# Build the Winograd B-side sums of the FFN input product straight from the transposed tiles in PSUM, and spread that work over the output projection

A Trainium2 kernel in raw Bass, reviewed for correctness before it was run.

## The reference

~~~python
import jax, jax.numpy as jnp
from jax import lax
import numpy as np
D_MODEL = 1024
BATCH = 1
SEQ = 1024
DEPTH = 1
CHUNK = 64
N_LEFT_CHUNKS = 8
BAND_CHUNKS = N_LEFT_CHUNKS + 1
BAND = BAND_CHUNKS * CHUNK
LEFT_PAD = N_LEFT_CHUNKS * CHUNK
MIX_WIDTH = D_MODEL
CONV_WIDTH = MIX_WIDTH // 2
ATTN_WIDTH = MIX_WIDTH - CONV_WIDTH
HEAD_DIM = 64
N_HEADS = ATTN_WIDTH // HEAD_DIM
CONV_GROUPS = 8
CONV_K = 3
REL_CLIP = 128
D_FF = -(-8 * D_MODEL // (3 * 256)) * 256
PROJ_WIDTH = 3 * CONV_WIDTH + 3 * ATTN_WIDTH
EPS = 1e-6
NEG_INF = -1e30
kernel_name = "hybrid_shortconv_chunkattn_sandwich_trunk"
def rms_norm(x, g):
    xf = x.astype(jnp.float32)
    y = xf * lax.rsqrt(jnp.mean(xf * xf, axis=-1, keepdims=True) + EPS)
    return (y * g.astype(jnp.float32)).astype(x.dtype)
def group_rms_norm(y, g, n_groups):
    b, s, w = y.shape
    yf = y.astype(jnp.float32).reshape(b, s, n_groups, w // n_groups)
    yf = yf * lax.rsqrt(jnp.mean(yf * yf, axis=-1, keepdims=True) + EPS)
    return (yf.reshape(b, s, w) * g.astype(jnp.float32)).astype(y.dtype)
def short_gated_conv(h, b_gate, c_gate, w_conv):
    s = h.shape[1]
    u = c_gate * h
    up = jnp.pad(u, ((0, 0), (CONV_K - 1, 0), (0, 0)))
    out = up[:, 0:s] * w_conv[:, 0]
    for k in range(1, CONV_K):
        out = out + up[:, k:k + s] * w_conv[:, k]
    return b_gate * out
def chunked_band_attention(q, k, v, rel_bias):
    b, s, _ = q.shape
    nc = s // CHUNK
    qc = q.reshape(b, nc, CHUNK, N_HEADS, HEAD_DIM) * (HEAD_DIM ** -0.5)
    kp = jnp.pad(k, ((0, 0), (LEFT_PAD, 0), (0, 0))).reshape(b, nc + N_LEFT_CHUNKS, CHUNK, N_HEADS, HEAD_DIM)
    vp = jnp.pad(v, ((0, 0), (LEFT_PAD, 0), (0, 0))).reshape(b, nc + N_LEFT_CHUNKS, CHUNK, N_HEADS, HEAD_DIM)
    kb = jnp.concatenate([kp[:, o:o + nc] for o in range(BAND_CHUNKS)], axis=2)
    vb = jnp.concatenate([vp[:, o:o + nc] for o in range(BAND_CHUNKS)], axis=2)
    scores = jnp.einsum('bcqhd,bckhd->bhcqk', qc, kb).astype(jnp.float32)
    qi = jnp.arange(CHUNK)[:, None]
    kj = jnp.arange(BAND)[None, :]
    rel_idx = jnp.clip(qi - kj + LEFT_PAD, -REL_CLIP, REL_CLIP) + REL_CLIP
    bias = rel_bias.astype(jnp.float32)[:, rel_idx]
    key_pos = jnp.arange(nc)[:, None] * CHUNK - LEFT_PAD + jnp.arange(BAND)[None, :]
    valid = key_pos >= 0
    scores = jnp.where(valid[None, None, :, None, :], scores + bias[None, :, None], NEG_INF)
    p = jax.nn.softmax(scores, axis=-1).astype(v.dtype)
    o = jnp.einsum('bhcqk,bckhd->bcqhd', p, vb)
    return o.reshape(b, s, ATTN_WIDTH)
def setup_inputs(seed: int = 0) -> dict:
    key = jax.random.key(seed)
    ks = jax.random.split(key, 14)
    f32 = jnp.float32
    def gain(k, n):
        return 1.0 + 0.1 * jax.random.normal(k, (DEPTH, n), f32)
    return {
        "x": jax.random.normal(ks[0], (BATCH, SEQ, D_MODEL), f32),
        "w_in": jax.random.normal(ks[1], (DEPTH, D_MODEL, PROJ_WIDTH), f32) * D_MODEL ** -0.5,
        "w_conv": jax.random.normal(ks[2], (DEPTH, CONV_WIDTH, CONV_K), f32) * CONV_K ** -0.5,
        "rel_bias": 0.5 * jax.random.normal(ks[3], (DEPTH, N_HEADS, 2 * REL_CLIP + 1), f32),
        "g_conv_out": gain(ks[4], CONV_WIDTH),
        "g_attn_out": gain(ks[5], ATTN_WIDTH),
        "w_out": jax.random.normal(ks[6], (DEPTH, MIX_WIDTH, D_MODEL), f32) * MIX_WIDTH ** -0.5,
        "g_pre_mix": gain(ks[7], D_MODEL),
        "g_post_mix": gain(ks[8], D_MODEL),
        "g_pre_ffn": gain(ks[9], D_MODEL),
        "g_post_ffn": gain(ks[10], D_MODEL),
        "w_ffn_in": jax.random.normal(ks[11], (DEPTH, D_MODEL, 2 * D_FF), f32) * D_MODEL ** -0.5,
        "w_ffn_out": jax.random.normal(ks[12], (DEPTH, D_FF, D_MODEL), f32) * D_FF ** -0.5,
    }
def reference(x, w_in, w_conv, rel_bias, g_conv_out, g_attn_out, w_out,
              g_pre_mix, g_post_mix, g_pre_ffn, g_post_ffn, w_ffn_in, w_ffn_out):
    for l in range(DEPTH):
        h = rms_norm(x, g_pre_mix[l])
        proj = jnp.einsum('bsd,dp->bsp', h, w_in[l])
        hc, bg, cg, q, k, v = jnp.split(proj, 6, axis=-1)
        y_conv = short_gated_conv(hc, bg, cg, w_conv[l])
        y_attn = chunked_band_attention(q, k, v, rel_bias[l])
        y = jnp.concatenate([group_rms_norm(y_conv, g_conv_out[l], CONV_GROUPS),
                             group_rms_norm(y_attn, g_attn_out[l], N_HEADS)], axis=-1)
        y = jnp.einsum('bsm,md->bsd', y, w_out[l])
        x = x + rms_norm(y, g_post_mix[l])
        h = rms_norm(x, g_pre_ffn[l])
        gate, up = jnp.split(jnp.einsum('bsd,df->bsf', h, w_ffn_in[l]), 2, axis=-1)
        f = jnp.einsum('bsf,fd->bsd', jax.nn.silu(gate) * up, w_ffn_out[l])
        x = x + rms_norm(f, g_post_ffn[l])
    return x
_drawn_inputs = setup_inputs
def setup_inputs(seed=0):
    import zlib
    import numpy as np
    out = dict(_drawn_inputs(seed))
    spreads = {}
    factors = {}
    for name, (base, spread) in spreads.items():
        noise = np.random.default_rng([zlib.crc32(name.encode()), seed]).standard_normal(out[name].shape)
        drawn = base * np.exp(spread * noise) if base else spread * noise
        out[name] = __import__('jax').numpy.asarray(drawn.astype(out[name].dtype))
    for name, factor in factors.items():
        out[name] = (out[name] * factor).astype(out[name].dtype)
    return out
~~~

## The kernel before

This version passed the check below.

Parts that the change does not touch are left out, as marked.

~~~python
from contextlib import ExitStack, contextmanager
import concourse.bass as bass
from concourse import mybir
F32 = mybir.dt.float32
F32R = mybir.dt.float32r
I32 = mybir.dt.int32
ALU = mybir.AluOpType
ACT = mybir.ActivationFunctionType
P = 128
EPS = 1e-6
NEG = -1e30
class Chain:
    def __init__(self, engine, sem):
        self.engine, self.sem, self.count, self.base = engine, sem, 0, 0
    def __call__(self, instruction):
        instruction.then_inc(self.sem, 1)
        self.count += 1
        self.engine.wait_ge(self.sem, self.base + self.count)
    @contextmanager
    def loop(self, i, rounds, per_round):
        before = self.count
        self.base = i * per_round
# ... lines 23 to 26 left out
def trunk_layer(nc, x, w_in, w_conv, rel_bias, g_conv_out, g_attn_out, w_out, g_pre_mix, g_post_mix,
                g_pre_ffn, g_post_ffn, w_ffn_in, w_ffn_out, out):
    _, SEQ, D = x.shape
    _, CONV, TAPS = w_conv.shape
    _, HEADS, REL = rel_bias.shape
    ATTN = g_attn_out.shape[1]
    FF = w_ffn_out.shape[1]
    HD = ATTN // HEADS
    CLIP = (REL - 1) // 2
    CHUNK = 64
    LEFT = 8 * CHUNK
    NT = SEQ // P
    KT = D // P
    PAIRS = HEADS // 2
    UNITS = 2 * NT
    BAND = LEFT + P
    STEPS = NT + 1
    HALF = SEQ // 2
    NF = FF // P
    assert CONV // P == PAIRS and NT == 8 and KT == 8 and HD == 64 and D == SEQ == 1024 and NF == 22
    OUT0 = 6 * PAIRS
    PASSES = [(0, 1, 2), (3, 4, 5), (6, 7)]
    ROWS = [0, 1, 2, 4, 5, 6, 7, 3] + [3, 7, 6, 0, 1, 2, 4, 5] + [5, 4, 2, 3, 7, 6, 0, 1]
    LOAD = list(range(8)) + [7, 6, 5] + list(range(8, 13)) + [12, 11, 10] + list(range(13, 18))
    AGAIN = 6
    FIN0 = OUT0 + max(LOAD) + 1
    NOUT = len(PASSES) * KT
    OPS = 7
    PLAIN = 2
    ROUNDS = NF - PLAIN
    SPILLED = 16
# ... lines 58 to 62 left out
    KEPT = NF - 18
# ... lines 64 to 68 left out
    x2_d = nc.dram_tensor("x2_scratch", [SEQ, D], F32, kind="Internal").ap()
    act_d = nc.dram_tensor("act_scratch", [SPILLED * P, SEQ], F32, kind="Internal").ap()
    ERW = BAND + P - 1
    ext_d = nc.dram_tensor("bias_scratch", [HEADS, ERW], F32, kind="Internal").ap()
    ctx = ExitStack()
    with ctx:
        def sb(name, shape, dt=F32):
            return ctx.enter_context(nc.sbuf_tensor(name, shape, dt))
        def sem(name):
            return ctx.enter_context(nc.semaphore(name))
# ... lines 79 to 81 left out
        with nc.sbuf_tensor("arena", [P, NF * SEQ], F32) as arena:
# ... lines 83 to 107 left out
        psum = ctx.enter_context(nc.psum_tensor("psum", [P, 4 * 1024], F32))
        PP = [psum[:, n * 1024:(n + 1) * 1024] for n in range(4)]
        def row(n, width=SEQ, at=0):
            return arena[:, n * SEQ + at:n * SEQ + at + width]
        yT = 0
        BIAS = 8
        QN, KN, VN, V = 13, 14, 15, 18
        CV, CU, CR = 19, 20, 21
        cu = row(CU, SEQ + TAPS - 1)
        q_parts, k_parts = [[ws[:, slot, part, :] for part in range(2)] for slot in (2, 3)]
        bias = arena[:, BIAS * SEQ:BIAS * SEQ + HEADS * BAND]
        s_sb = [misc[:, n * BAND:(n + 1) * BAND] for n in range(2)] + [row(n, BAND) for n in (16, 17)]
        pT = [misc[:, (2 + n) * BAND:(3 + n) * BAND] for n in range(2)]
        turned = misc[:, :].rearrange("p (h b) -> p h b", b=BAND)
        ext = row(CR, ERW)[0:HEADS, :]
        relb = row(CU, REL)[0:HEADS, :]
        JUNK = CV
        GPRE = VN
        YS, XS, EVEN, ODD = (16, 19, 12), (13, 14, 17, 18), 20, 21
        GPM, GPF = [misc[:, n * SEQ:(n + 1) * SEQ] for n in range(2)]
        junk_out = misc[:, 2 * SEQ:2 * SEQ + 512].bitcast(mybir.dt.bfloat16)
        T14, T32 = 0, 8
        even_h, odd_h = [[hT[:, part, :, :].rearrange("p k (m e s) -> p k m e s", e=2, s=P)[:, :, :, e, :]
                          for part in range(2)] for e in range(2)]
        t14 = [arena_r[:, T14 * SEQ:(T14 + KT) * SEQ].rearrange("p (k m a s) -> p k m a s", k=KT, a=2, s=P)[:, :, :, part, :]
               for part in range(2)]
        t32 = arena_r[:, T32 * SEQ:(T32 + 8) * SEQ].rearrange("p (b a k c) -> p b a k c", b=2, a=2, k=KT)
        def b_operand(i, part, k):
            if i == 0:
                return even_h[part][:, k]
            if i == 1:
                return t32[:, :, part, 4 + k, :]
            if i == 2:
                return t32[:, :, part, k, :]
            if i == 3:
                return even_h[part][:, 4 + k]
            if i == 4:
                return t14[part][:, k]
            if i == 5:
                return t14[part][:, 4 + k]
            return odd_h[part][:, 4 + k]
        def w_op(i):
            both = ws[:, ffn_slot(i // 2), i % 2, :]
            return both[:, 0:512], both[:, 512:1024]
        u2, u3, c22, s11, s4 = [misc[:, n * 512:(n + 1) * 512] for n in range(5)]
        s1, s2 = [o_raw[:, 4 * n:4 * n + 4, :].rearrange("p i c -> p (i c)") for n in range(2)]
        a11, a12, a21, a22 = [raw[:, gu, at:at + 512] for gu in range(2) for at in (0, 512)]
        s3 = a21
        w_raw = (a11, s2, s3, a12, s1, a22, s4)
        BANK = [psum[:, n * 512:(n + 1) * 512] for n in range(4)]
        def blocks(ap):
            return ap.rearrange("p (m s) -> p m s", s=P)
        def act_half(n, e):
            return row(n).rearrange("p (m e s) -> p m e s", e=2, s=P)[:, :, e, :]
        sil = [misc[:, n * SEQ:(n + 1) * SEQ] for n in range(2)]
        a3 = arena[:, :].rearrange("p (f s) -> p f s", s=SEQ)
        x2t = [a3[:, 2 * n:2 * n + 2, 0:HALF] for n in range(4)]
        yt = [a3[:, 8 + 2 * n:10 + 2 * n, 0:HALF] for n in range(4)]
        hflat = hT[:, :, :, :].rearrange("p a k s -> p (a k s)")
        def banks_for_h(n):
            if n < NT:
                return {5: (1536, 1024), 7: (2560, 1024)}.get(n, (1024 * (n % 3), 512) if n < 4 else (0, 512))
            return {0: (2048, 512), 1: (2048, 512), 2: (2048, 512), 3: (0, 512), 4: (1024, 512),
                    5: (512, 1024), 6: (2560, 1024), 7: (512, 1024)}[n - NT]
        def h_psum(n, half):
            at, step = banks_for_h(n)
            return psum[:, at + half * step:at + half * step + 512]
        def h_parts(part, n):
            at, step = banks_for_h(n)
            to = hT[:, part, :, n % NT * P:(n % NT + 1) * P]
# ... lines 178 to 191 left out
        def mix_slot(c):
            return c % (4 if c // KT == 2 else 2)
        def a_slot(a, width, phase):
            if phase == "mix" and width <= 256:
                return tuple(ws[:, 3, a // 2, at:at + width] for at in (a % 2 * 512, a % 2 * 512 + 256))
# ... lines 197 to 239 left out
        conv_factors = sem("conv_factors")
        conv_rs = sem("conv_rs")
        conv_stat = sem("conv_stat")
        conv_var = sem("conv_var")
        o_var = sem("o_var")
        o_rs = sem("o_rs")
        y_rs = sem("y_rs")
        x2_rs = sem("x2_rs")
        pool_seq = sem("pool_seq")
        conv_norm = sem("conv_norm")
        oT_psum = sem("oT_psum")
        oT_read = sem("oT_read")
        t_made = sem("t_made")
        t_hi = sem("t_hi")
        t_lo = sem("t_lo")
        s_made = sem("s_made")
        prod = sem("prod")
        p1_copied = sem("p1_copied")
        u2_made = sem("u2_made")
        u3_made = sem("u3_made")
        c22_made = sem("c22_made")
        c21_made = sem("c21_made")
        c12_made = sem("c12_made")
        sil1_done = sem("sil1_done")
        sil2_done = sem("sil2_done")
# ... lines 265 to 293 left out
        OUT_AT = 768
# ... lines 295 to 300 left out
        LAST = PAIRS - 1
        FILLS = {False: [(1, 2, 3)] + [(1, 1, 1, 1, 1)] * 7 + [(0, 1, 1, 1, 4)],
                 True: [(1, 1, 1)] + [(0, 1, 1, 1, 0)] * 5 + [(0, 1, 0, 1, 0)] * 3}
        STATS_AT, NORMS_AT = (5, 0), ((7, 1), (8, 0))
        @block.sync
        def _(sp):
# ... lines 307 to 313 left out
            def load_x(i):
                sp.dma_start(row(XS[i % 4]), x_d[i * P:(i + 1) * P, :]).then_inc(xr_landed[i % 4], 16)
            X_AFTER = {12: 4, 13: 5, 14: 6, 17: 7}
            o_hc, o_bg, o_cg, o_q, o_k, o_v = [CONV * n for n in range(6)]
# ... lines 318 to 371 left out
            for part in range(2):
                sp.wait_ge(out_ready, NT + part)
                sp.dma_start(out_d[(NT - 1) * P:NT * P, part * HALF:(part + 1) * HALF], yt[3][:, part]
                             ).then_inc(last_stored, 16)
# ... lines 376 to 488 left out
        def _(pe):
            mm = nc.tensor.matmul
            tr = nc.tensor.transpose
            def transpose_h(n, src):
                pe.wait_ge(h_ready, n + 1)
                for k in range(KT):
                    to = h_psum(n, k // 4)[:, k % 4 * P:(k % 4 + 1) * P]
                    last = tr(to, row(src)[:, k * P:(k + 1) * P], ident[:, :])
                last.then_inc(hT_psum, 1)
            def project(slot, k, pair, columns=((0, HALF), (HALF, SEQ)), signal=True):
                w = [ws[:, slot, part, k * P:(k + 1) * P] for part in range(2)]
                for wp, hp in ((0, 0), (0, 1), (1, 0)):
# ... lines 501 to 634 left out
            def out_pair(i):
                return i % 4 if i < 6 else i - 4
            def down(slot, a, tiles, pairs, width, phase, first, last_k, done, signal=True):
                hi, lo = a_slot(a, width, phase)
                for n, tile in enumerate(tiles):
# ... lines 640 to 642 left out
                    for part, (ap, wp) in enumerate(((hi, 0), (hi, 1), (lo, 0))):
                        for half in range(2):
                            last = mm(pair[:, half * 512:(half + 1) * 512], ap[:, tile * P:(tile + 1) * P],
                                      ws[:, slot, wp, half * 512:(half + 1) * 512],
                                      start=(first is not None and part == 0), stop=(last_k and part == 2))
                    if last_k and n < len(tiles) - 1:
                        last.then_inc(done, 1)
                if signal:
                    last.then_inc(chunk_used, 1)
                return last
            pe.wait_ge(unit_free, PAIRS * UNITS + 1)
            before = {10: 0, 12: 1, 13: 2, 19: 3, 21: 4, 23: 5}
            for c in range(len(PASSES) * KT):
                p, m = c // KT, c % KT
                tiles = PASSES[p]
                if c in before:
                    i = before[c]
                    pe.wait_ge(y_copied, 3 if i < 3 else 6)
                    if i in (1, 2, 5):
                        pe.wait_ge(hT_done, NT + i)
                    transpose_h(NT + i, YS[i % 3])
                if c == 2:
                    for half in range(2):
                        pe.wait_ge(half_free[half], OUT0 - 3)
                    transpose_o(PAIRS, 3)
                if c == 3:
                    pe.wait_ge(oT_read, PAIRS)
                    pe.wait_ge(conv_sq, PAIRS)
                    conv_stats(PP[3]).then_inc(conv_stat, 1)
                if c == 6:
                    pe.wait_ge(conv_rs, PAIRS)
                    conv_norms(PP[3], 0, NT).then_inc(conv_norm, 1)
                pe.wait_ge(w_split, OUT0 + LOAD[c] + 1)
                pe.wait_ge(a_split, c + 1)
                def begin(n, p=p):
                    if p == 1 and n == 0:
                        pe.wait_ge(mix_done, 1)
                    if p == 1 and n >= 1:
                        pe.wait_ge(y_copied, n)
                    if p == 2 and n == 0:
                        pe.wait_ge(hT_done, NT + 3)
                    if p == 2 and n == 1:
                        pe.wait_ge(y_copied, 4)
                down(out_slot(c), mix_slot(c), range(len(tiles)), [out_pair(i) for i in tiles], len(tiles) * P, "mix",
                     begin if m == 0 else None, m == KT - 1, y_psum)
            def first_tiles(c, at, end):
                if at == 0:
                    pe.wait_ge(w_split, FIN0 + c + 1)
                for k in range(KT):
                    project(ffn_slot(c), k, c, ((at, end),), end == SEQ)
            pe.wait_ge(hT_done, NT + 4)
            first_tiles(0, 0, HALF)
            first_tiles(1, 0, HALF)
            pe.wait_ge(y_copied, NT)
            first_tiles(2, 0, HALF)
            transpose_h(NT + 6, YS[6 % 3])
            first_tiles(3, 0, HALF)
            transpose_h(NT + 7, YS[7 % 3])
            pe.wait_ge(hT_done, NT + 7)
            first_tiles(2, HALF, 6 * P)
            pe.wait_ge(hT_done, 2 * NT)
            for c in range(4):
                first_tiles(c, 6 * P if c == 2 else HALF, SEQ)
            def multiply(n, i, free=()):
                pe.wait_ge(w_split, n * OPS + OP0 + i + 1)
                for done, value in free:
                    pe.wait_ge(done, value)
                hi, lo = w_op(i)
                bank = BANK[(0, 1, 2, 0, 3, 2, 3)[i]]
                fresh_bank = i not in (3, 6)
                for k in range(4):
                    for w, part in ((hi, 0), (hi, 1), (lo, 0)):
                        last = mm(blocks(bank), w[:, k * P:(k + 1) * P], b_operand(i, part, k),
                                  start=fresh_bank and k == 0 and w is hi and part == 0,
                                  stop=k == 3 and w is lo, skip_group_check=True)
                last.then_inc(prod, 1)
            def seven(n, started=True):
# ... lines 720 to 725 left out
                multiply(n, 6, ((c22_made, n + 1),))
            pe.wait_ge(t_lo, 8)
            seven(0, False)
            with pe.Fori(1, ROUNDS) as n:
# ... lines 730 to 766 left out
        def _(act):
            go = nc.scalar.activation
            def high(g, slot, raw_slot, wait_used):
                act.wait_ge(raw_landed[raw_slot], (g // 2) * 16 + 16 if isinstance(g, int) else g)
                if wait_used is not None:
                    act.wait_ge(chunk_used, wait_used)
                go(ws[:, slot, 0, :], raw[:, raw_slot, :], ACT.Copy).then_inc(w_hi, 1)
            def high_r(landed, slot, raw_slot, wait_used):
                act.wait_ge(raw_landed[raw_slot], landed)
                act.wait_ge(chunk_used, wait_used)
                go(ws[:, slot, 0, :], raw[:, raw_slot, :], ACT.Copy).then_inc(w_hi, 1)
            last_junk = []
            def square(src, dst, acc, done):
# ... lines 780 to 782 left out
                last_junk.append(done)
            def high_hT(n):
                act.wait_ge(hT_psum, n + 1)
                for src, dst in h_parts(0, n):
                    last = go(dst, src, ACT.Copy)
# ... lines 788 to 802 left out
            for h in range(4):
                go(bias[:, (4 + h) * BAND:(5 + h) * BAND], turned[:, h, ::-1], ACT.Copy).then_inc(bias_turned, 1)
            scale = HD ** -0.5
            act.wait_ge(chunk_used, 1)
            go(q_parts[0], PP[3], ACT.Copy, scale=scale).then_inc(qk_high, 1)
            act.wait_ge(chunk_used, 2)
            go(k_parts[0], PP[2], ACT.Copy).then_inc(qk_high, 1)
            act.wait_ge(proj_free, 2)
            act.wait_ge(chunk_used, 3)
            go(row(VN), PP[1], ACT.Copy).then_inc(proj_free, 1)
            def exp(t, u):
                act.wait_ge(biased, unit(t, u) + 1)
# ... lines 815 to 817 left out
            def read_pT(t, u):
                _, n = keys(u)
                act.wait_ge(pT_psum, unit(t, u) + 1)
                go(pT[u % 2][:, 0:min(n, 512)], PP[2][:, 0:min(n, 512)], ACT.Copy).then_inc(pT_act, 1)
            def square_o(t, u):
                act.wait_ge(unit_free, unit(t, u) + 2)
# ... lines 824 to 839 left out
            def high_q(t):
                act.wait_ge(scores_psum, t * NT + NT)
                for half in range(2):
                    act.wait_ge(half_free[half], chunk(t, 3) - 2)
                go(q_parts[0], row(QN), ACT.Copy, scale=scale).then_inc(qk_high, 1)
            def high_k(t):
                for half in range(2):
                    act.wait_ge(half_free[half], chunk(t, 4) - 2)
                go(k_parts[0], row(KN), ACT.Copy).then_inc(qk_high, 1)
            def step(t, s):
                u = 2 * (s - 1)
                more = t < LAST
                if s == 0:
                    high_in(t, 1)
                    exp(t, 0)
                    act.wait_ge(vT_psum, t + 1)
                    go(row(V, 512), PP[2][:, 0:512], ACT.Copy).then_inc(v_ready, 1)
                    exp(t, 1)
                    if more:
# ... lines 859 to 924 left out
            def split_out_w(c):
                g = OUT0 + LOAD[c]
                act.wait_ge(raw_landed[g % 2], (g // 2) * 16 + 16)
                act.wait_ge(chunk_used, OUT0 - 1 if c < 2 else OUT0 + c - 2)
                go(ws[:, out_slot(c), 0, :], raw[:, g % 2, :], ACT.Copy).then_inc(w_hi, 1)
            def split_out_a(c):
                tiles = PASSES[c // KT]
# ... lines 932 to 939 left out
                hi, _ = a_slot(mix_slot(c), width, "mix")
                go(hi, row(yT + ROWS[c], width, tiles[0] * P), ACT.Copy).then_inc(a_hi, 1)
            for t in range(PAIRS):
                for s in range(STEPS):
                    step(t, s)
            square_conv(LAST)
            def copy_y(i):
                done, value = {0: (y_psum, 1), 1: (y_psum, 2), 2: (chunk_used, OUT0 + KT),
                               3: (y_psum, 3), 4: (y_psum, 4), 5: (chunk_used, OUT0 + 2 * KT),
                               6: (y_psum, 5), 7: (chunk_used, OUT0 + 3 * KT)}[i]
                act.wait_ge(done, value)
                if i >= 3:
                    act.wait_ge(hT_psum, NT + i - 2)
                pair = i % 4 if i < 6 else i - 4
                go(row(YS[i % 3]), PP[pair], ACT.Copy).then_inc(y_copied, 1)
            def sq_y(i):
                act.wait_ge(y_copied, i + 1)
                square(row(YS[i % 3]), junk_out, ssq[:, 8 + i:9 + i], (y_sq, i + 1))
            def sq_x2(i):
                act.wait_ge(x2_ready, i + 1)
                act.dma_start(x2_d[i * P:(i + 1) * P, :], row(XS[i % 4])).then_inc(x2_stored[i % 4], 16)
                square(row(XS[i % 4]), junk_out, ssq[:, 16 + i:17 + i], (x2_sq, i + 1))
            def high_t(m):
                act.wait_ge(t_made, m + 1)
                if m == 2:
                    for n in range(2):
                        act.wait_ge(x2_stored[n], 16 * (NT // 4))
                go(t14[0][:, :, m, :], row(EVEN).rearrange("p (k s) -> p k s", s=P), ACT.Copy).then_inc(t_hi, 1)
                go(t32[:, m // 2, 0, :, m % 2 * P:(m % 2 + 1) * P], row(ODD).rearrange("p (k s) -> p k s", s=P),
                   ACT.Copy).then_inc(t_hi, 1)
            tasks = {7: [(copy_y, 0), (sq_y, 0)], 8: [(copy_y, 1), (copy_y, 2), (sq_y, 1), (sq_y, 2)],
                     9: [(sq_x2, 0)], 10: [(sq_x2, 1), (high_hT, NT)], 11: [(sq_x2, 2)],
                     12: [(high_hT, NT + 1)], 13: [(high_hT, NT + 2)],
                     15: [(copy_y, 3), (sq_y, 3)], 16: [(copy_y, 4), (copy_y, 5), (sq_y, 4)], 17: [(sq_y, 5), (sq_x2, 3)],
                     18: [(sq_x2, 4)], 19: [(high_hT, NT + 3), (sq_x2, 5)], 20: [(high_t, 0)],
                     21: [(high_hT, NT + 4)], 22: [(high_t, 1)], 23: [(high_hT, NT + 5)]}
            for c in range(1, NOUT):
                for ahead in split_ahead(c):
                    split_out(ahead)
                if c == 4:
                    act.wait_ge(oT_psum, PAIRS)
                    spread_conv(PAIRS - 1)
                for task, i in tasks.get(c, ()):
                    task(i)
            high(FIN0, ffn_slot(0), 0, FIN0 + AGAIN - 2)
            high(FIN0 + 1, ffn_slot(1), 1, FIN0 + AGAIN - 1)
            copy_y(6), sq_y(6), copy_y(7), sq_y(7)
            high(FIN0 + 2, ffn_slot(2), 0, FIN0 + AGAIN)
            sq_x2(6)
            high(FIN0 + 3, ffn_slot(3), 1, FIN0 + AGAIN)
            sq_x2(7), high_hT(NT + 6), high_hT(NT + 7)
            high_t(2)
            def silu(j):
                act.wait_ge(chunk_used, j * 2 + FIN0 + AGAIN + 1)
                go(sil[j], PP[2 * j], ACT.Silu).then_inc(silu_done, 1)
            MADE = {1: 3, 2: 2, 4: 1, 6: 4}
            def high_op(n, i, done, value):
                if i in MADE:
                    act.wait_ge(s_made, n * 4 + MADE[i])
                else:
                    act.wait_ge(raw_landed[i // 5], (n + RAW0 + 1) * 16)
                act.wait_ge(done, value)
                go(w_op(i)[0], w_raw[i], ACT.Copy).then_inc(w_hi, 1)
            def next_op(n, i):
                high_op(n + 1, i, prod, n * OPS + i + 1)
            def copy_first(n):
                act.wait_ge(prod, n * OPS + 1)
                act.wait_ge(act_done, n * 2 + 2 * PLAIN)
                go(u2, BANK[0], ACT.Copy).then_inc(p1_copied, 1)
            def silu_even(n):
                act.wait_ge(prod, n * OPS + 4)
# ... lines 1011 to 1031 left out
            def high_a(r, c, hf, f):
                if not isinstance(r, int) or c >= 4:
                    act.wait_ge(chunk_used, r + USED0 + c - 3)
                hi, _ = a_slot(c % 4, 512, "ffn")
                go(hi, arena[:, bass.ds(f * SEQ + hf * HALF, HALF)], ACT.Copy).then_inc(a_hi, 1)
            def out_landed(c):
                return (FOUT_RAW0 + c // 2 + 1) * 16
            def high_w(landed, c, done, value):
                act.wait_ge(raw_landed[c % 2], landed)
                act.wait_ge(done, value)
                go(ws[:, ffn_slot(c), 0, :], raw[:, c % 2, :], ACT.Copy).then_inc(w_hi, 1)
            def ffn_high(r, landed, c, hf, f, with_w=True, between=()):
                high_a(r, c, hf, f)
# ... lines 1045 to 1064 left out
            def copy_f(n):
                act.wait_ge(*((f_psum, n + 1) if n < 3 else (chunk_used, USED0 + NF)))
                go(yt[n], PP[n].rearrange("p (a b) -> p a b", a=2), ACT.Copy).then_inc(f_copied, 1)
            def sq_f(i):
                if i < 4:
# ... lines 1070 to 1093 left out
        def _(dve):
# ... lines 1095 to 1103 left out
            def low(n_hi, slot, raw_slot):
                dve.wait_ge(w_hi, n_hi)
                tt(ws[:, slot, 1, :], raw[:, raw_slot, :], ws[:, slot, 0, :].bitcast(F32),
                   ALU.subtract).then_inc(w_split, 1)
            def low_hT(n):
                dve.wait_ge(hT_hi, n + 1)
                for (src, dst), (_, hi) in zip(h_parts(1, n), h_parts(0, n)):
# ... lines 1111 to 1132 left out
            scale = HD ** -0.5
            stt(q_parts[1], PP[3], scale, q_parts[0].bitcast(F32), ALU.mult, ALU.subtract).then_inc(proj_free, 1)
            tt(k_parts[1], PP[2], k_parts[0].bitcast(F32), ALU.subtract).then_inc(proj_free, 1)
            dve.wait_ge(proj_free, 2)
            nc.vector.memset(nmax[:, :], 0.0).then_inc(qk_ready, 2)
# ... lines 1138 to 1153 left out
            def read_o(t, u, at):
                dve.wait_ge(o_psum, unit(t, u) + 1)
                if t < LAST and at == STATS_AT:
                    ts(var[:, :], PP[2][:, 0:16], 1.0 / HD, EPS, ALU.mult, ALU.add).then_inc(conv_var, 1)
                if t < LAST and at in NORMS_AT:
                    half = 512 * NORMS_AT.index(at)
# ... lines 1160 to 1167 left out
            def read_half(t, f, half):
# ... lines 1169 to 1179 left out
                else:
                    out = row(CV, HALF, at)
                tt(out, PP[3][:, at:at + HALF], row(CV, HALF, at), ALU.mult).then_inc(half_free[half], 1)
                dve.wait_ge(half_free[half], g - 2)
            def low_in(t, f):
                g = chunk(t, f)
                low(g + 1, g % 2, g % 2)
            def low_q(t):
                dve.wait_ge(qk_high, t * 2 + 3)
                stt(q_parts[1], row(QN), scale, q_parts[0].bitcast(F32), ALU.mult, ALU.subtract).then_inc(qk_ready, 1)
            def low_k(t):
                dve.wait_ge(qk_high, t * 2 + 4)
                tt(k_parts[1], row(KN), k_parts[0].bitcast(F32), ALU.subtract).then_inc(qk_ready, 1)
            def step(t, s):
                u = 2 * (s - 1)
# ... lines 1195 to 1267 left out
            def o_norm(t):
                dve.wait_ge(o_sq, t * UNITS)
                tt(o_eps[:, :], o_eps[:, :], osq[:, :], ALU.add).then_inc(o_var, 1)
            def o_scale(t):
                dve.wait_ge(o_rs, t)
# ... lines 1273 to 1287 left out
            def split_out_a(c):
                tiles = PASSES[c // KT]
                width = len(tiles) * P
                hi, lo = a_slot(mix_slot(c), width, "mix")
                dve.wait_ge(a_hi, c + 1)
                tt(lo, row(yT + ROWS[c], width, tiles[0] * P), hi.bitcast(F32), ALU.subtract
                   ).then_inc(a_split, 1)
            for t in range(PAIRS):
                for s in range(STEPS):
                    step(t, s)
            read_half(LAST, 2, 1)
            def norm_y(i):
                dve.wait_ge(y_rs, i + 1)
                y, xs = row(YS[i % 3]), row(XS[i % 4])
                chain(stt(y, y, yrs[:, i:i + 1], GPM, ALU.mult, ALU.mult))
                dve.wait_ge(xr_landed[i % 4], 16 * (i // 4) + 16)
                tt(xs, y, xs, ALU.add).then_inc(x2_ready, 1)
            def norm_x2(i):
                dve.wait_ge(x2_rs, i + 1)
                stt(row(YS[i % 3]), row(XS[i % 4]), x2rs[:, i:i + 1], GPF, ALU.mult, ALU.mult
                    ).then_inc(h_ready, 1)
            def make_t(m):
                even, odd = [row(n).rearrange("p (k s) -> p k s", s=P) for n in (EVEN, ODD)]
                for to, h in ((even, even_h), (odd, odd_h)):
                    chain(tt(to, h[0][:, :, m, :].bitcast(F32), h[1][:, :, m, :].bitcast(F32), ALU.add))
                b11, b21, b12, b22 = row(EVEN, 512), row(EVEN, 512, 512), row(ODD, 512), row(ODD, 512, 512)
                chain(tt(b11, b12, b11, ALU.subtract))
                chain(tt(b12, b22, b12, ALU.subtract))
                chain(tt(b22, b22, b11, ALU.subtract))
                tt(b21, b21, b22, ALU.subtract).then_inc(t_made, 1)
            def low_t(m):
                dve.wait_ge(t_hi, 2 * m + 1)
                tt(t14[1][:, :, m, :], row(EVEN).rearrange("p (k s) -> p k s", s=P), t14[0][:, :, m, :].bitcast(F32),
                   ALU.subtract).then_inc(t_lo, 1)
                dve.wait_ge(t_hi, 2 * m + 2)
                at = slice(m % 2 * P, (m % 2 + 1) * P)
                tt(t32[:, m // 2, 1, :, at], row(ODD).rearrange("p (k s) -> p k s", s=P),
                   t32[:, m // 2, 0, :, at].bitcast(F32), ALU.subtract).then_inc(t_lo, 1)
                dve.wait_ge(t_lo, 2 * m + 2)
            def conv_last_stats(_):
                dve.wait_ge(conv_stat, 1)
                ts(var[:, :], PP[3][:, 0:16], 1.0 / HD, EPS, ALU.mult, ALU.add).then_inc(conv_var, 1)
            def conv_last(_):
                dve.wait_ge(conv_norm, 1)
                stt(row(PAIRS - 1), PP[3], cur[:, 3:4], row(CV), ALU.mult, ALU.mult).then_inc(mix_done, 1)
                dve.wait_ge(mix_done, 1)
            def attn_last(_):
                o_finish(PAIRS, PP[3])
            tasks = {1: [(attn_last, 0)], 3: [(conv_last_stats, 0)], 5: [(conv_last, 0)],
                     8: [(norm_y, 0)], 9: [(norm_y, 1), (norm_x2, 0)], 10: [(norm_y, 2), (norm_x2, 1), (low_hT, NT)],
                     11: [(norm_x2, 2)], 12: [(low_hT, NT + 1)], 13: [(low_hT, NT + 2)],
                     16: [(norm_y, 3)], 17: [(norm_y, 4), (norm_x2, 3)], 18: [(norm_y, 5), (norm_x2, 4)],
                     19: [(low_hT, NT + 3), (norm_x2, 5), (make_t, 0)], 20: [(low_t, 0), (make_t, 1)],
                     21: [(low_hT, NT + 4)], 22: [(low_t, 1)], 23: [(low_hT, NT + 5)]}
            for c in range(1, NOUT):
                for ahead in split_ahead(c):
                    split_out(ahead)
                if c == 1:
                    o_scale(PAIRS)
                if c == KT:
                    dve.wait_ge(gmix_landed, 32)
                for task, i in tasks.get(c, ()):
                    task(i)
            low(FIN0 + 1, ffn_slot(0), 0)
            low(FIN0 + 2, ffn_slot(1), 1)
            norm_y(6)
            low(FIN0 + 3, ffn_slot(2), 0)
            norm_x2(6), norm_y(7)
            low(FIN0 + 4, ffn_slot(3), 1)
            low_hT(NT + 6), norm_x2(7), low_hT(NT + 7)
            for n in range(4):
                dve.wait_ge(x2_stored[n], 16 * (NT // 4))
            make_t(2), low_t(2), make_t(3), low_t(3)
            def multiply_plain(j):
                dve.wait_ge(silu_done, j + 1)
                dve.wait_ge(chunk_used, j * 2 + FIN0 + AGAIN + 2)
                tt(row(16 + j), sil[j], PP[2 * j + 1], ALU.mult).then_inc(act_done, 2)
            def combine(op, out, a, b, n, value):
                tt(out, a, b, op).then_inc(s_made, 1)
                dve.wait_ge(s_made, n * 4 + value)
            def s_first(n):
                for gu in range(2):
                    dve.wait_ge(raw_landed[gu], (n + RAW0 + 1) * 16)
                combine(ALU.add, s1, a21, a22, n, 1)
                combine(ALU.subtract, s3, a11, a21, n, 2)
            def s_second(n):
                combine(ALU.subtract, s2, s1, a11, n, 3)
                combine(ALU.subtract, s4, a12, s2, n, 4)
            def low_op(n, i):
                dve.wait_ge(w_hi, n * OPS + OP0 + i + 1)
                hi, lo = w_op(i)
                tt(lo, w_raw[i], hi.bitcast(F32), ALU.subtract).then_inc(w_split, 1)
            def add_bank(n, i, out, a, bank, made):
                dve.wait_ge(prod, n * OPS + i)
                tt(out, a, bank, ALU.add).then_inc(made, 1)
                dve.wait_ge(made, n + 1)
            def times_silu(n, out, e, gate_part, up_part, done, free=None):
                dve.wait_ge(done, n + 1)
                if free:
                    dve.wait_ge(*free)
                tt(act_half(out, e), blocks(gate_part), blocks(up_part), ALU.mult).then_inc(act_done, 1)
            def ffn_in(n, out, free=None):
                dve.wait_ge(p1_copied, n + 1)
                add_bank(n, 2, u2, u2, BANK[1], u2_made)
                s_first(n + 1)
                low_op(n + 1, 0)
                add_bank(n, 3, u3, u2, BANK[2], u3_made)
                s_second(n + 1)
                low_op(n + 1, 1), low_op(n + 1, 2)
                add_bank(n, 5, c22, u3, BANK[3], c22_made)
                low_op(n + 1, 3), low_op(n + 1, 4)
                add_bank(n, 6, u3, u3, BANK[2], c21_made)
                low_op(n + 1, 5)
                times_silu(n, out, 0, s11, u3, sil1_done, free)
                add_bank(n, 7, u2, u2, BANK[3], c12_made)
                low_op(n + 1, 6)
                times_silu(n, out, 1, u2, c22, sil2_done)
            s_first(0), s_second(0)
            low_op(0, 0), low_op(0, 1)
            multiply_plain(0)
            for i in range(2, 6):
                low_op(0, i)
            multiply_plain(1)
            low_op(0, 6)
            with dve.Fori(0, (SPILLED - PLAIN) // 2) as nn:
                for par in range(2):
                    ffn_in(nn * 2 + par, 16 + par, (act_stored[par], nn * 16 + 16))
            for n in range(SPILLED - PLAIN, ROUNDS - 1):
                j = n + PLAIN
                ffn_in(n, j, (act_stored[j % 2], 16 * SPILLED // 2) if j < 18 else None)
            def low_a(r, c, hf, f):
                hi, lo = a_slot(c % 4, 512, "ffn")
                dve.wait_ge(a_hi, r + NOUT + c + 1)
                tt(lo, arena[:, bass.ds(f * SEQ + hf * HALF, HALF)], hi.bitcast(F32), ALU.subtract
                   ).then_inc(a_split, 1)
            def low_w(r, c):
# ... lines 1424 to 1428 left out
            def norm_f(i):
# ... lines 1430 to 1438 left out
                for part in (slice(0, 1), slice(1, 2)) if i == NT - 1 else (slice(0, 2),):
                    chain(stt(yt[n][:, part], y[:, part], rst[:, 0:1], gain[:, part], ALU.mult, ALU.mult))
                    tt(yt[n][:, part], yt[n][:, part], x2t[n][:, part], ALU.add).then_inc(out_ready, 1)
            n = ROUNDS - 1
            dve.wait_ge(p1_copied, n + 1)
# ... lines 1444 to 1476 left out
_INS = ["x", "w_in", "w_conv", "rel_bias", "g_conv_out", "g_attn_out", "w_out", "g_pre_mix", "g_post_mix",
        "g_pre_ffn", "g_post_ffn", "w_ffn_in", "w_ffn_out"]
def kernel(**inputs):
# ... lines 1480 to 1484 left out
    for name in _INS:
        a = np.ascontiguousarray(inputs[name])
        arrays[f"in_{name}"] = a
        args.append(nc.dram_tensor(f"in_{name}", a.shape, mybir.dt.from_np(a.dtype), kind="ExternalInput").ap())
    out = nc.dram_tensor("out_0", inputs["x"].shape, F32, kind="ExternalOutput").ap()
# ... lines 1490 to 1492 left out
~~~

## The change

The seven-product scheme for the FFN input needs the sums T1 to T4 of the transposed activations. This version stops rebuilding those activations from their high and low halves in `hT`. ScalarE copies each even tile out of PSUM (`copy_even`), and VectorE forms T1 and T2 from the odd tile still in PSUM (`first_t`), then T3 and T4 in place over the even copy (`second_t`). This takes fewer VectorE operations per tile pair, and the work starts earlier, during the output projection, so less is left before the FFN products. The storage is regrouped as `t34` and `t12`, and new semaphores `e_copied` and `t_first` hold TensorE off the PSUM banks still being read.

~~~diff
--- before.py
+++ after.py
@@ -122,30 +122,31 @@
         ext = row(CR, ERW)[0:HEADS, :]
         relb = row(CU, REL)[0:HEADS, :]
         JUNK = CV
         GPRE = VN
-        YS, XS, EVEN, ODD = (16, 19, 12), (13, 14, 17, 18), 20, 21
+        YS, XS, ODD = (16, 19, 12), (13, 14, 17, 18), 21
+        EVEN = [row(20), row(15), row(20), o_raw[:, :, :].rearrange("p i c -> p (i c)")]
         GPM, GPF = [misc[:, n * SEQ:(n + 1) * SEQ] for n in range(2)]
         junk_out = misc[:, 2 * SEQ:2 * SEQ + 512].bitcast(mybir.dt.bfloat16)
-        T14, T32 = 0, 8
+        T34, T12 = 0, 8
         even_h, odd_h = [[hT[:, part, :, :].rearrange("p k (m e s) -> p k m e s", e=2, s=P)[:, :, :, e, :]
                           for part in range(2)] for e in range(2)]
-        t14 = [arena_r[:, T14 * SEQ:(T14 + KT) * SEQ].rearrange("p (k m a s) -> p k m a s", k=KT, a=2, s=P)[:, :, :, part, :]
+        t34 = [arena_r[:, T34 * SEQ:(T34 + KT) * SEQ].rearrange("p (k m a s) -> p k m a s", k=KT, a=2, s=P)[:, :, :, part, :]
                for part in range(2)]
-        t32 = arena_r[:, T32 * SEQ:(T32 + 8) * SEQ].rearrange("p (b a k c) -> p b a k c", b=2, a=2, k=KT)
+        t12 = arena_r[:, T12 * SEQ:(T12 + 8) * SEQ].rearrange("p (b a k c) -> p b a k c", b=2, a=2, k=KT)
         def b_operand(i, part, k):
             if i == 0:
                 return even_h[part][:, k]
             if i == 1:
-                return t32[:, :, part, 4 + k, :]
+                return t12[:, :, part, 4 + k, :]
             if i == 2:
-                return t32[:, :, part, k, :]
+                return t34[part][:, k]
             if i == 3:
                 return even_h[part][:, 4 + k]
             if i == 4:
-                return t14[part][:, k]
+                return t12[:, :, part, k, :]
             if i == 5:
-                return t14[part][:, 4 + k]
+                return t34[part][:, 4 + k]
             return odd_h[part][:, 4 + k]
         def w_op(i):
             both = ws[:, ffn_slot(i // 2), i % 2, :]
             return both[:, 0:512], both[:, 512:1024]
@@ -248,8 +249,10 @@
         pool_seq = sem("pool_seq")
         conv_norm = sem("conv_norm")
         oT_psum = sem("oT_psum")
         oT_read = sem("oT_read")
+        e_copied = sem("e_copied")
+        t_first = sem("t_first")
         t_made = sem("t_made")
         t_hi = sem("t_hi")
         t_lo = sem("t_lo")
         s_made = sem("s_made")
@@ -659,8 +662,15 @@
                     i = before[c]
                     pe.wait_ge(y_copied, 3 if i < 3 else 6)
                     if i in (1, 2, 5):
                         pe.wait_ge(hT_done, NT + i)
+                    if i == 1:
+                        pe.wait_ge(e_copied, 1)
+                    if i == 2:
+                        pe.wait_ge(t_first, 2)
+                    if i == 5:
+                        pe.wait_ge(t_first, 4)
+                        pe.wait_ge(e_copied, 3)
                     transpose_h(NT + i, YS[i % 3])
                 if c == 2:
                     for half in range(2):
                         pe.wait_ge(half_free[half], OUT0 - 3)
@@ -680,8 +690,9 @@
                     if p == 1 and n >= 1:
                         pe.wait_ge(y_copied, n)
                     if p == 2 and n == 0:
                         pe.wait_ge(hT_done, NT + 3)
+                        pe.wait_ge(e_copied, 2)
                     if p == 2 and n == 1:
                         pe.wait_ge(y_copied, 4)
                 down(out_slot(c), mix_slot(c), range(len(tiles)), [out_pair(i) for i in tiles], len(tiles) * P, "mix",
                      begin if m == 0 else None, m == KT - 1, y_psum)
@@ -690,18 +701,22 @@
                     pe.wait_ge(w_split, FIN0 + c + 1)
                 for k in range(KT):
                     project(ffn_slot(c), k, c, ((at, end),), end == SEQ)
             pe.wait_ge(hT_done, NT + 4)
+            pe.wait_ge(e_copied, 3)
             first_tiles(0, 0, HALF)
             first_tiles(1, 0, HALF)
             pe.wait_ge(y_copied, NT)
             first_tiles(2, 0, HALF)
             transpose_h(NT + 6, YS[6 % 3])
             first_tiles(3, 0, HALF)
+            pe.wait_ge(t_first, 6)
             transpose_h(NT + 7, YS[7 % 3])
             pe.wait_ge(hT_done, NT + 7)
+            pe.wait_ge(e_copied, 4)
             first_tiles(2, HALF, 6 * P)
             pe.wait_ge(hT_done, 2 * NT)
+            pe.wait_ge(t_first, 8)
             for c in range(4):
                 first_tiles(c, 6 * P if c == 2 else HALF, SEQ)
             def multiply(n, i, free=()):
                 pe.wait_ge(w_split, n * OPS + OP0 + i + 1)
@@ -958,22 +973,32 @@
             def sq_x2(i):
                 act.wait_ge(x2_ready, i + 1)
                 act.dma_start(x2_d[i * P:(i + 1) * P, :], row(XS[i % 4])).then_inc(x2_stored[i % 4], 16)
                 square(row(XS[i % 4]), junk_out, ssq[:, 16 + i:17 + i], (x2_sq, i + 1))
+            def copy_even(m):
+                n = NT + 2 * m
+                act.wait_ge(hT_psum, n + 1)
+                if m == 2:
+                    act.wait_ge(t_lo, 2)
+                for half in range(1 if banks_for_h(n)[1] == 512 else 2):
+                    width = SEQ if banks_for_h(n)[1] == 512 else 512
+                    at = banks_for_h(n)[0] + half * banks_for_h(n)[1]
+                    last = go(EVEN[m][:, half * 512:half * 512 + width], psum[:, at:at + width], ACT.Copy)
+                last.then_inc(e_copied, 1)
             def high_t(m):
                 act.wait_ge(t_made, m + 1)
                 if m == 2:
                     for n in range(2):
                         act.wait_ge(x2_stored[n], 16 * (NT // 4))
-                go(t14[0][:, :, m, :], row(EVEN).rearrange("p (k s) -> p k s", s=P), ACT.Copy).then_inc(t_hi, 1)
-                go(t32[:, m // 2, 0, :, m % 2 * P:(m % 2 + 1) * P], row(ODD).rearrange("p (k s) -> p k s", s=P),
+                go(t34[0][:, :, m, :], EVEN[m].rearrange("p (k s) -> p k s", s=P), ACT.Copy).then_inc(t_hi, 1)
+                go(t12[:, m // 2, 0, :, m % 2 * P:(m % 2 + 1) * P], row(ODD).rearrange("p (k s) -> p k s", s=P),
                    ACT.Copy).then_inc(t_hi, 1)
             tasks = {7: [(copy_y, 0), (sq_y, 0)], 8: [(copy_y, 1), (copy_y, 2), (sq_y, 1), (sq_y, 2)],
-                     9: [(sq_x2, 0)], 10: [(sq_x2, 1), (high_hT, NT)], 11: [(sq_x2, 2)],
-                     12: [(high_hT, NT + 1)], 13: [(high_hT, NT + 2)],
+                     9: [(sq_x2, 0)], 10: [(sq_x2, 1), (high_hT, NT), (copy_even, 0)], 11: [(sq_x2, 2)],
+                     12: [(high_hT, NT + 1)], 13: [(high_hT, NT + 2), (copy_even, 1)], 14: [(high_t, 0)],
                      15: [(copy_y, 3), (sq_y, 3)], 16: [(copy_y, 4), (copy_y, 5), (sq_y, 4)], 17: [(sq_y, 5), (sq_x2, 3)],
-                     18: [(sq_x2, 4)], 19: [(high_hT, NT + 3), (sq_x2, 5)], 20: [(high_t, 0)],
-                     21: [(high_hT, NT + 4)], 22: [(high_t, 1)], 23: [(high_hT, NT + 5)]}
+                     18: [(sq_x2, 4)], 19: [(high_hT, NT + 3), (sq_x2, 5)],
+                     21: [(high_hT, NT + 4), (copy_even, 2)], 22: [(high_t, 1)], 23: [(high_hT, NT + 5)]}
             for c in range(1, NOUT):
                 for ahead in split_ahead(c):
                     split_out(ahead)
                 if c == 4:
@@ -986,10 +1011,9 @@
             copy_y(6), sq_y(6), copy_y(7), sq_y(7)
             high(FIN0 + 2, ffn_slot(2), 0, FIN0 + AGAIN)
             sq_x2(6)
             high(FIN0 + 3, ffn_slot(3), 1, FIN0 + AGAIN)
-            sq_x2(7), high_hT(NT + 6), high_hT(NT + 7)
-            high_t(2)
+            sq_x2(7), high_t(2), high_hT(NT + 6), copy_even(3), high_hT(NT + 7)
             def silu(j):
                 act.wait_ge(chunk_used, j * 2 + FIN0 + AGAIN + 1)
                 go(sil[j], PP[2 * j], ACT.Silu).then_inc(silu_done, 1)
             MADE = {1: 3, 2: 2, 4: 1, 6: 4}
@@ -1305,25 +1329,27 @@
             def norm_x2(i):
                 dve.wait_ge(x2_rs, i + 1)
                 stt(row(YS[i % 3]), row(XS[i % 4]), x2rs[:, i:i + 1], GPF, ALU.mult, ALU.mult
                     ).then_inc(h_ready, 1)
-            def make_t(m):
-                even, odd = [row(n).rearrange("p (k s) -> p k s", s=P) for n in (EVEN, ODD)]
-                for to, h in ((even, even_h), (odd, odd_h)):
-                    chain(tt(to, h[0][:, :, m, :].bitcast(F32), h[1][:, :, m, :].bitcast(F32), ALU.add))
-                b11, b21, b12, b22 = row(EVEN, 512), row(EVEN, 512, 512), row(ODD, 512), row(ODD, 512, 512)
-                chain(tt(b11, b12, b11, ALU.subtract))
-                chain(tt(b12, b22, b12, ALU.subtract))
-                chain(tt(b22, b22, b11, ALU.subtract))
-                tt(b21, b21, b22, ALU.subtract).then_inc(t_made, 1)
+            def first_t(m):
+                n = NT + 2 * m + 1
+                t1, t2 = row(ODD, 512), row(ODD, 512, 512)
+                dve.wait_ge(e_copied, m + 1)
+                chain(tt(t1, h_psum(n, 0), EVEN[m][:, 0:512], ALU.subtract))
+                tt(t2, h_psum(n, 1), t1, ALU.subtract).then_inc(t_first, 2)
+            def second_t(m):
+                b11, b21, t2 = EVEN[m][:, 0:512], EVEN[m][:, 512:1024], row(ODD, 512, 512)
+                dve.wait_ge(t_first, 2 * m + 2)
+                tt(b11, t2, b11, ALU.subtract)
+                tt(b21, b21, t2, ALU.subtract).then_inc(t_made, 1)
             def low_t(m):
                 dve.wait_ge(t_hi, 2 * m + 1)
-                tt(t14[1][:, :, m, :], row(EVEN).rearrange("p (k s) -> p k s", s=P), t14[0][:, :, m, :].bitcast(F32),
+                tt(t34[1][:, :, m, :], EVEN[m].rearrange("p (k s) -> p k s", s=P), t34[0][:, :, m, :].bitcast(F32),
                    ALU.subtract).then_inc(t_lo, 1)
                 dve.wait_ge(t_hi, 2 * m + 2)
                 at = slice(m % 2 * P, (m % 2 + 1) * P)
-                tt(t32[:, m // 2, 1, :, at], row(ODD).rearrange("p (k s) -> p k s", s=P),
-                   t32[:, m // 2, 0, :, at].bitcast(F32), ALU.subtract).then_inc(t_lo, 1)
+                tt(t12[:, m // 2, 1, :, at], row(ODD).rearrange("p (k s) -> p k s", s=P),
+                   t12[:, m // 2, 0, :, at].bitcast(F32), ALU.subtract).then_inc(t_lo, 1)
                 dve.wait_ge(t_lo, 2 * m + 2)
             def conv_last_stats(_):
                 dve.wait_ge(conv_stat, 1)
                 ts(var[:, :], PP[3][:, 0:16], 1.0 / HD, EPS, ALU.mult, ALU.add).then_inc(conv_var, 1)
@@ -1334,11 +1360,11 @@
             def attn_last(_):
                 o_finish(PAIRS, PP[3])
             tasks = {1: [(attn_last, 0)], 3: [(conv_last_stats, 0)], 5: [(conv_last, 0)],
                      8: [(norm_y, 0)], 9: [(norm_y, 1), (norm_x2, 0)], 10: [(norm_y, 2), (norm_x2, 1), (low_hT, NT)],
-                     11: [(norm_x2, 2)], 12: [(low_hT, NT + 1)], 13: [(low_hT, NT + 2)],
+                     11: [(norm_x2, 2)], 12: [(low_hT, NT + 1), (first_t, 0)], 13: [(low_hT, NT + 2), (second_t, 0)], 15: [(low_t, 0)],
                      16: [(norm_y, 3)], 17: [(norm_y, 4), (norm_x2, 3)], 18: [(norm_y, 5), (norm_x2, 4)],
-                     19: [(low_hT, NT + 3), (norm_x2, 5), (make_t, 0)], 20: [(low_t, 0), (make_t, 1)],
+                     19: [(low_hT, NT + 3), (norm_x2, 5)], 20: [(first_t, 1), (second_t, 1)],
                      21: [(low_hT, NT + 4)], 22: [(low_t, 1)], 23: [(low_hT, NT + 5)]}
             for c in range(1, NOUT):
                 for ahead in split_ahead(c):
                     split_out(ahead)
@@ -1349,16 +1375,18 @@
                 for task, i in tasks.get(c, ()):
                     task(i)
             low(FIN0 + 1, ffn_slot(0), 0)
             low(FIN0 + 2, ffn_slot(1), 1)
+            first_t(2)
             norm_y(6)
             low(FIN0 + 3, ffn_slot(2), 0)
             norm_x2(6), norm_y(7)
             low(FIN0 + 4, ffn_slot(3), 1)
+            second_t(2), low_t(2)
             low_hT(NT + 6), norm_x2(7), low_hT(NT + 7)
             for n in range(4):
                 dve.wait_ge(x2_stored[n], 16 * (NT // 4))
-            make_t(2), low_t(2), make_t(3), low_t(3)
+            first_t(3), second_t(3)
             def multiply_plain(j):
                 dve.wait_ge(silu_done, j + 1)
                 dve.wait_ge(chunk_used, j * 2 + FIN0 + AGAIN + 2)
                 tt(row(16 + j), sil[j], PP[2 * j + 1], ALU.mult).then_inc(act_done, 2)
@@ -1401,8 +1429,9 @@
                 times_silu(n, out, 0, s11, u3, sil1_done, free)
                 add_bank(n, 7, u2, u2, BANK[3], c12_made)
                 low_op(n + 1, 6)
                 times_silu(n, out, 1, u2, c22, sil2_done)
+            low_t(3)
             s_first(0), s_second(0)
             low_op(0, 0), low_op(0, 1)
             multiply_plain(0)
             for i in range(2, 6):
~~~

## The check

The check is the build for the chip, then a run in the instruction-level simulator with its race detector on. The run must end, and the outputs must be finite and agree with the reference within bounds. The ways it can end:

A. it passes
B. a data race: two accesses to the same memory (SBUF, PSUM or DRAM) that nothing orders, a PSUM bank conflict among them
C. a semaphore race: a wait that different increments can meet, or an increment or clear that is not ordered with a wait and can change what the wait sees
D. deadlock or hang: instructions wait on each other for ever, whether the build finds the cycle, the simulator stops, or the run times out
E. NaN or inf turns up in an output or on the way
F. wrong values: finite, but they differ from the reference by more than the check allows
G. a read of memory that was never written or still holds another tile's data, or an access out of bounds
H. the build refuses the kernel: no space, an operand or instruction that the hardware rules do not allow, or a check of the builder such as low-precision accumulation
I. the chip stops the program with an error

## The review, before the run

**Algebra and layout.** `first_t` gives t1 = B12 − B11 and t2 = B22 − t1. `second_t` gives t2 − B11 = B22 − B12 = T3 and B21 − t2 = T4, the same signs as before. EVEN now holds [T3, T4] and ODD holds [T1, T2]. `b_operand` follows: 1 → `t12` 4+k, 2 → `t34` k, 4 → `t12` k, 5 → `t34` 4+k. Both operand shapes were already used against `blocks(bank)`. T3 gains two extra fp32 roundings, which is harmless. Each `tt` has one PSUM input at most.

**PSUM reuse by TensorE.** Each tile with a new reader was followed to its next overwrite.
- NT in PP[2]: overwritten by NT+1, after `e_copied` 1.
- NT+1 in PP[2]: overwritten by NT+2, after `t_first` 2.
- NT+2 in PP[2]: overwritten by pass 2 tile 6, after `e_copied` 2.
- NT+3 in PP[0] and NT+4 in PP[1]: NT+5 takes their second halves after `t_first` 4 and `e_copied` 3. `first_tiles(0…)` and `first_tiles(1…)` come later still.
- NT+5 at 512 and 1536: overwritten by NT+7, after `t_first` 6.
- NT+6 at 2560 and 3584: overwritten by `first_tiles(2, HALF, …)`, after `e_copied` 4.
- NT+7: overwritten by the last `first_tiles`, after `t_first` 8.

**Counts.** `t_first` rises by 2 per m (2, 4, 6, 8), against waits of 2m+2. `e_copied` rises once per m, also for m=3 with its two copies. ScalarE completes in order, and `high_hT` already signals only on its last copy. `t_made`, `t_hi` and `t_lo` keep their old totals, and each semaphore has one producer.

**SBUF reuse.**
- Row 20 serves m=0 and m=2. `copy_even(2)` waits `t_lo` 2, so `low_t(0)` has read it; `low_t(0)` had itself waited for `high_t(0)`.
- Row 15 serves m=1 and lies in `t12` b=1, part 1. Only `low_t(2)` and `low_t(3)` write there, after `low_t(1)`.
- ODD is rewritten only after the previous `low_t`, which ends on `dve.wait_ge(t_lo, 2 * m + 2)`.
- `o_raw` serves m=3 and aliases s1 and s2. `low_t(3)` still precedes `s_first(0)`, and no instruction was put between the old and new places.
- `high_t(0)` at c=14 writes rows 0–7, columns 0–127, and `low_t(0)` writes 128–255. Those yT columns belong to pass 0 (0–383), whose splits are done by c=7. Rows 8–11 held the attention bias.
- `low_t(2)` now precedes the VectorE `x2_stored` waits but writes row 14. It waits `t_hi` 5, and `high_t(2)` waited x2_stored[0] and [1] first, so the store is ordered transitively.

**Same-engine hazards.** t1 is chained before t2 reads it, and `second_t` waits `t_first`. Its two operations touch disjoint halves, and the second one signals.

**Deadlock.** PE c=13 needs DVE c=12, which needs ACT c=10 and c=12. ACT c=14 needs DVE c=13, and DVE c=15 needs ACT c=14. In the tail, `high_t(2)` needs `second_t(2)`, which comes after `low(FIN0 + 4…)` and needs only the earlier `high(FIN0 + 3…)`. `high_hT(NT + 6)` follows `high_t(2)` on ScalarE, and `low_hT(NT + 6)` follows `low_t(2)` on VectorE. PE's `t_first` 8 needs `first_t(3)`, which does not wait for `high_t(3)`. No cycle was found.

**Least trusted place.** `copy_even(m)` follows `high_hT(NT + 2m)` on ScalarE, and `high_hT` has already released VectorE's `low_hT(NT + 2m)`. Both then read the same two banks, for example PP[2] for m=0, and nothing orders them. By the Trainium skill's PSUM page, two engines reading one bank and quadrant at once is a collision on silicon. As data it is two reads, which an ordinary race check leaves alone. If the simulator's bank check counts reads against reads, this is where it stops. All write-against-read pairs in these banks are ordered.

A second, smaller doubt is the unshown code that touches rows 15, 20 and 21 or `o_raw`. The visible row map leaves them free from c=10 on.

Chances: A 0.61, B 0.27, C 0.02, D 0.03, E 0.01, F 0.03, G 0.01, H 0.01, I 0.01.

Forecast: A

## The result

The version failed with a data race.

~~~text
PsumBankConflict: PSUM bank conflict (core 0): DVE READ(psum) and the earlier Activation READ(psum) both use PSUM bank 4, partitions 0-31, and nothing orders them: the earlier instruction is Activation instruction #318 and engine DVE is only synchronized with Activation instructions through #317. Two engines may not access one 2048-byte PSUM bank within the same 32-partition quadrant at the same time, reads included and whether or not their bytes overlap (here partitions 0-127 on Activation and 0-127 on DVE): the bank is one single-ported RAM per partition and the hardware does not arbitrate. On trn2 the NEFF runs to completion and NRT reports TRAINIUM_NC_ERROR_TYPE_PSUM_COLLISION (NRT_EXEC_COMPLETED_WITH_ERR, code 1004), a colliding read can return corrupted data and a colliding Activation or DVE write is mostly dropped; measured for every pairing of a PE write, an Activation read or write and a DVE read or write in one block, clean across quadrants and across banks. Order the two with a semaphore wait, or put them on different banks. (neuron-cc's scheduler fences such pairs, in a pass concourse does not run; Tile serializes the accesses to each PSUM bank.)
Prior Instruction I-5502 : ACT Activation wait:S[hT_psum]>=9 out=[dt.float32@arena_set+20480:[[22528, 128], [1, 1024]]] in=[dt.float32@psum_set+2048:[[4096, 128], [1, 1024]], 0, 1, 0] func=ActivationFunctionType.Copy  update:S[e_copied]++1
Current Instruction I-6973 : DVE TensorTensor wait:S[hT_hi]>=9 out=[dt.float32r@hT_set+8192:[[16384, 128], [1024, 8], [1, 128]]] in=[dt.float32@psum_set+2048:[[4096, 128], [1, 1024]], dt.float32@hT_set:[[16384, 128], [1024, 8], [1, 128]]] op=AluOpType.subtract  update:S[hT_done]++1
~~~

## The repair

A later version passed the same check. Against the failing version:

~~~diff
--- before.py
+++ after.py
@@ -1125,18 +1125,24 @@
                     chain(tt(a, y, y, ALU.mult))
                     chain(stt(a, a, -0.5, v, ALU.mult, ALU.mult))
                     chain(stt(y, a, 1.5, y, ALU.add, ALU.mult))
             def low(n_hi, slot, raw_slot):
                 dve.wait_ge(w_hi, n_hi)
                 tt(ws[:, slot, 1, :], raw[:, raw_slot, :], ws[:, slot, 0, :].bitcast(F32),
                    ALU.subtract).then_inc(w_split, 1)
             def low_hT(n):
                 dve.wait_ge(hT_hi, n + 1)
+                if n >= NT and n % 2 == 0:
+                    m = (n - NT) // 2
+                    dve.wait_ge(e_copied, m + 1)
+                    tt(even_h[1][:, :, m, :], EVEN[m].rearrange("p (k s) -> p k s", s=P),
+                       even_h[0][:, :, m, :].bitcast(F32), ALU.subtract).then_inc(hT_done, 1)
+                    return
                 for (src, dst), (_, hi) in zip(h_parts(1, n), h_parts(0, n)):
                     last = tt(dst, src, hi.bitcast(F32), ALU.subtract)
                 last.then_inc(hT_done, 1)
             dve.wait_ge(gpre_landed, 16)
             def norm_x(n):
                 if n >= 2:
                     dve.wait_ge(x_rs, n // 2)
                 stt(row(n), row(n), xrs[:, n:n + 1], row(GPRE), ALU.mult, ALU.mult).then_inc(h_ready, 1)
             dve.wait_ge(x_sq, 2)
~~~

## Why

**The fault.** `copy_even(0)` on ScalarE and `low_hT(NT)` on VectorE read the same PSUM tile, and no semaphore orders the two reads.

**The addresses.** For n = NT, `banks_for_h` gives `0: (2048, 512)`. The tile therefore fills fp32 columns 2048 to 3071 of `psum`, which is PP[2]. At 512 columns per bank, these are banks 4 and 5. `copy_even(0)` reads them in one copy of width 1024 into `row(20)`. The message shows this as `psum_set+2048` in and `arena_set+20480` out, and 20480 is 20 × 1024. `low_hT(NT)` subtracts from the same `psum_set+2048`, again 1024 wide.

**The order of events.** The ScalarE task list for c = 10 now ends `(high_hT, NT), (copy_even, 0)`. `high_hT(NT)` raises `hT_hi`, and `low_hT` starts with `dve.wait_ge(hT_hi, n + 1)`, which is a wait for 9 here. Once `high_hT(NT)` completes, both engines are free to go. ScalarE runs its next instruction, the copy, which needs only `hT_psum` at 9. VectorE runs the subtraction.

This agrees with the tool's report: the copy is Activation instruction #318, and VectorE is synchronized only through #317. The copy signals `e_copied`. In the failing version VectorE waits on `e_copied` only in `first_t`, which for m = 0 comes at c = 12, after `low_hT(NT)` at c = 10.

Before the change there was no such pair. In the code shown, ScalarE read each transposed tile only in `high_hT`, VectorE followed it through `hT_hi`, and `make_t` read `hT` in SBUF.

**Other tiles.** The run stopped at the first conflict. From the code, m = 1, 2 and 3 have the same shape: `copy_even(m)` follows `high_hT(NT + 2 * m)`, while `low_hT(NT + 2 * m)` is released by the latter. No run shows those reports. The odd tiles are different. In the code shown, ScalarE reads them only in `high_hT`, and each `first_t(m)` follows the `low_hT` of its odd tile on VectorE.

**The repair.** The new branch in `low_hT` takes exactly the even tiles with n >= NT. `dve.wait_ge(e_copied, m + 1)` places VectorE after the ScalarE copy. The `tt` then takes `EVEN[m]` from SBUF instead of PSUM, and `return` skips the old PSUM reads. VectorE no longer reads an even tile with n >= NT from PSUM, so the conflicting pair is gone. This cures the fault and does not merely hide it. The wait is needed in any case, because `EVEN[m]` must be filled before it is read.

The values are kept. `EVEN[m]` is an fp32 copy of the tile, and `even_h[1][:, :, m, :]` is the slice of `hT` that tile NT + 2m fills. The in-place update in `second_t(m)` comes later on VectorE for every m: c = 10 before c = 13, c = 13 before c = 20, c = 21 before the tail, and `low_hT(NT + 6)` before `second_t(3)`. `hT_done` still rises once per tile. The repair changes nothing else.

**Not settled.** Adding only the wait, with the subtraction still reading PSUM, should also order the pair. That is not run.

## On a chip

Yes, harm is likely wherever the two reads overlap in time. The Trainium skill's PSUM page reports that a ScalarE read and a VectorE read of one bank and quadrant raised `PSUM_COLLISION` on all 20 executes with overlapping streams, with mostly wrong data in the colliding reads and the run ending in status 1004. This rests on that page and the tool message; the kernel itself was not run on a chip.

## The review in hindsight

The review named the cause but chose another letter. Its least trusted place is the very pair the tool reports: `copy_even(m)` against `low_hT(NT + 2m)`, PP[2] for m=0, with "nothing orders them".

The step that went wrong is the weight given to "As data it is two reads, which an ordinary race check leaves alone." The review allowed that the bank check might count reads against reads, yet its forecast leaned on the check leaving them alone. The review had just cited the PSUM page on collisions, and that page counts reads against reads. The description of case B also names a PSUM bank conflict explicitly. Once the pair was found unordered, the suspicion stayed open, yet the forecast was a pass at 0.61.

The earlier version offered a further hint. There, ScalarE's only visible read of a transposed tile was in `high_hT`, before the signal that releases VectorE. `copy_even` is the first ScalarE read placed after that signal, with no VectorE wait on `e_copied` before `low_hT(NT)`.

## What to carry to other kernels

When a change adds a second reader to a PSUM tile, list every engine that reads or writes that bank and find the wait that orders each pair, reads against reads included. An instruction placed after the one that signals is not covered by that signal: a consumer waiting on the first copy may run beside the second. Where the new reader has already copied the tile to SBUF, the other engine can wait for the copy and read it there, as the repair does, provided nothing overwrites the copy before that read.
